# A change to a kernel

A Trainium2 kernel in raw Bass. Each change is traced through the code before it is run; then its result is given, and at the end why.

## The inputs

From the reference program:

~~~python
D_MODEL = 1024
BATCH = 1
SEQ = 512
DEPTH = 1
HG_WIDTH = D_MODEL // 2
HG_HEAD_DIM = 128
HG_HEADS = HG_WIDTH // HG_HEAD_DIM
ML_WIDTH = D_MODEL - HG_WIDTH
ML_V_DIM = 128
ML_HEADS = ML_WIDTH // ML_V_DIM
ML_QK_DIM = ML_V_DIM // 2
D_MIX = HG_WIDTH + ML_WIDTH
CONV_WIDTH = 4
D_FF = 2816
CHUNK = 64
EPS = 1e-6
SPLIT_SIZES = (HG_WIDTH, HG_WIDTH, HG_WIDTH, HG_WIDTH,
               ML_HEADS * ML_QK_DIM, ML_HEADS * ML_QK_DIM,
               ML_WIDTH, ML_WIDTH,
               ML_HEADS, ML_HEADS)
D_IN = 4 * HG_WIDTH + 2 * ML_HEADS * ML_QK_DIM + 2 * ML_WIDTH + 2 * ML_HEADS
DEPTH_2 = 2
MEM_LEN = 256
SGU_BLOCK = 128
A_GROUPS = 4
A_WIDTH = D_MODEL // 2
A_GROUP_DIM = A_WIDTH // A_GROUPS
POOL_WINDOWS = (2, 4, 8, 16)
B_WIDTH = D_MODEL // 2
B_GROUP_DIM = B_WIDTH // len(POOL_WINDOWS)
C_WIDTH = D_MODEL
CONV_K = 3
XATTN_HEADS = 4
XATTN_HEAD_DIM = D_MODEL // XATTN_HEADS
D_FF_2 = ((8 * D_MODEL // 3 + 127) // 128) * 128
FFN_CONV_K = 3
LN_EPS = 1e-5
def setup_inputs(seed=0):
    out = dict(first_inputs(seed))
    for name, value in second_inputs(seed + 1).items():
        if name != "x":
            out[name + "_2"] = value
    return out
def setup_inputs(seed=0):
    import zlib
    import numpy as np
    out = dict(_drawn_inputs(seed))
    spreads = {}
    factors = {'conv_b': 4.13,
     'sgu_ln_g_2': 6.784,
     'sgu_ln_b_2': 24.619,
     'sgu_b_2': 3.022,
     'ffn_conv_b_2': 8.0,
     'pool_scale_2': 3.492}
    for name, (base, spread) in spreads.items():
        noise = np.random.default_rng([zlib.crc32(name.encode()), seed]).standard_normal(out[name].shape)
        drawn = base * np.exp(spread * noise) if base else spread * noise
        out[name] = __import__('jax').numpy.asarray(drawn.astype(out[name].dtype))
    for name, factor in factors.items():
        out[name] = (out[name] * factor).astype(out[name].dtype)
    return out
~~~

## The kernel

This version passes the check below. Parts that the changes do not touch are left out, as marked.

~~~python
import concourse.bass as bass
from concourse import mybir
from contextlib import ExitStack
P = 128
T = 512
D = 1024
KD = D // P
FF = 2816
KF = FF // P
MEM = 256
NT = T // P
HEADS = 4
# ... lines 13 to 16 left out
SLOTS = 4
# ... lines 18 to 20 left out
OUTS = ["down0", "mixout", "down1", "about", "wo0", "down2", "cout", "wo1", "down3"]
U0, UNITS, IN0, USED0, _u, _in, _used = {}, {}, {}, {}, 0, 0, 0
for _name, _n in PHASES:
    U0[_name], UNITS[_name] = _u, _n
# ... lines 25 to 33 left out
TURN0 = {n: NT * i for i, n in enumerate(["start"] + OUTS)}
RMS_FIRST = {n: NT * i for i, n in enumerate(["down0", "mixout", "down1"])}
RMS_SECOND = {n: NT * i for i, n in enumerate(["start", "down0", "mixout"])}
# ... lines 37 to 46 left out
def build(nc, a):
    f32, f32r, u32 = mybir.dt.float32, mybir.dt.float32r, mybir.dt.uint32
    ACT, ALU, AX = mybir.ActivationFunctionType, mybir.AluOpType, mybir.AxisListType
    V, S, G = nc.vector, nc.scalar, nc.gpsimd
    ctx = ExitStack()
    with ctx:
        KB = 1024
# ... lines 54 to 58 left out
        a_hi = at("a_hi", [P, KD, T], f32r, 16 * KB)
        a_lo = at("a_lo", [P, KD, T], f32r, 32 * KB)
# ... lines 61 to 64 left out
        ident = at("ident", [P, P], f32, C0)
# ... lines 66 to 69 left out
        eps6, eps5, one, primed, eps24 = (small[:, n:n + 1] for n in range(5))
# ... lines 71 to 75 left out
        def arena(name, shape, dt, kb):
            return at(name, shape, dt, A0 + kb * KB)
# ... lines 78 to 123 left out
        gv = arena("gv", [P, NT, T], f32, 0)
        ug = arena("ug", [P, 4, T], f32, 8)
        PAD = 16
        pool = [arena(f"pool{n}", [P, 4, PAD + T], f32, 16 + 8.5 * n) for n in range(3)]
        ab_rows = arena("ab_rows", [P, 3, T], f32, 42)
        ws_t = arena("ws_t", [P, 4, P], f32, 48)
        pool_w = arena("pool_w", [P, 4, P], f32, 50)
        inv_cnt = arena("inv_cnt", [P, 4, PAD], f32, 52)
        bn = arena("bn", [P, NT, 6], f32, 52.5)
        mv4 = arena("mv4", [P, NT, 2], f32, 53)
        rs4 = arena("rs4", [P, NT], f32, 53.5)
# ... lines 135 to 140 stand in the diff
        k_mem = arena("k_mem", [P, KD, MEM], f32, 80)
        v_mem = arena("v_mem", [P, 2, D], f32, 0)
        q_at = arena("q_at", [P, KD, T], f32, 8)
# ... lines 144 to 149 stand in the diff
            return ctx.enter_context(nc.semaphore(name))
        w_loaded = [sem(f"w_loaded{s}") for s in range(SLOTS)]
        w_hi_done = sem("w_hi_done")
        w_split = sem("w_split")
        gemm_done = sem("gemm_done")
        out_used = sem("out_used")
        y_done = sem("y_done")
# ... lines 157 to 178 left out
        a_lo_tok = sem("a_lo_tok")
        a_hi_k = sem("a_hi_k")
        a_even = sem("a_even")
        a_odd = sem("a_odd")
# ... lines 183 to 191 left out
        dve_link = sem("dve_link")
        act_link = sem("act_link")
        SIG = {n: sem(n) for n in """gate_rows_mm c_columns_mm mlstm_m_mm mlstm_scores_mm mlstm_num_mm mlstm_den_mm cum_decay_mm
            keys_transposed rest_decay_mm state_add_mm level_scores_mm hgrn_out_mm attn_scores_mm probs_transposed
            attn_out_mm spatial_mm pool_mm mlstm_weight mlstm_square mlstm_rms gate_w_hi
            lb_sigmoid mconv_start mqk_ready f_row_log mlstm_v exp_neg_m
            mlstm_gate hgrn_input logf_ready cum_decay keys_fm rest_decay q_decay
            chunk_decay level_exp hgrn_square hgrn_rms sgu_v sgu_u sgu_std
# ... lines 200 to 206 left out
        def gemm_at(name, u, m=1):
            return 2 * (IN0[name] + u) + m + 1
# ... lines 209 to 216 left out
        def freed(name, u):
            kind, n = name.rstrip("0123"), int(name[-1]) if name[-1].isdigit() else 0
            if kind == "up":
                return ffn_banks, KF * n + u + 1
            if kind == "mixin":
                if u < 2:
                    return SIG["mconv_done"], 2 * u + 2
                if u < 4:
# ... lines 225 to 235 stand in the diff
        def hi_at(name, k=KD - 1):
            return GEN[name] + place(name, k) + 1
        def low_at(name, k):
            return (a_odd if k % 2 else a_even), GEN[name] // 2 + place(name, k) // 2 + 1
# ... lines 240 to 251 left out
        def _(sp):
# ... lines 253 to 329 left out
                sp.dma_start(a["out"][t], x[:, t, :]).then_inc(out_s, 16)
# ... lines 331 to 340 stand in the diff
                    gp.wait_ge(SIG["keys_decayed"], 1)
                elif l == 2:
# ... lines 343 to 346 left out
                mid = g[:, :, 0, hs - 1:hs].broadcast_to([P, HEADS * T // (2 * hs), hs])
                G.tensor_tensor(d[:, :, 1, :], g[:, :, 1, :], mid, ALU.subtract)
# ... lines 349 to 357 stand in the diff
            PARTS = ((w_hi, a_hi), (w_lo, a_hi), (w_hi, a_lo))
# ... lines 359 to 368 stand in the diff
                        last = mm(bank[:, b + m, cols], w[:, s, c0:c0 + P], act_in[:, k, cols],
                                  start=(k == 0 and j == 0), stop=(k == KD - 1 and j == 2))
                return last
            def feature_units(name, first, last):
                for u in range(first, last):
                    pe.wait_ge(w_split, U0[name] + u + 1)
                    bank_wait(name, u)
                    for m in range(2):
                        feature_tile(name, u, m, slice(0, T)).then_inc(gemm_done, 1)
            def head_units(name, gen):
                early, late = slice(0, T // 2), slice(T // 2, T)
# ... lines 380 to 397 left out
            def token_tile(name, u, t):
                s, b = (U0[name] + u) % SLOTS, 2 * (u % 2) + t // 2
                c0 = (t % 2) * 256
                for k in range(KD):
                    for j, (w, act_in) in enumerate(PARTS):
                        last = mm(bank[:, b, c0:c0 + 256], act_in[:, k, tok(t)], w[:, s, k * 256:k * 256 + 256],
                                  start=(k == 0 and j == 0), stop=(k == KD - 1 and j == 2))
                return last
            def token_units(name, first, last):
                for u in range(first, last):
                    pe.wait_ge(w_split, U0[name] + u + 1)
                    bank_wait(name, u)
                    for m in range(2):
                        token_tile(name, u, 2 * m)
                        token_tile(name, u, 2 * m + 1).then_inc(gemm_done, 1)
# ... lines 413 to 435 left out
            def down(name, f):
                n = UNITS[name]
                def part(u, t):
                    return rows_part(name, u, t, (h_hi, h_lo), lambda u: 2 * u, u == 0, u == n - 1)
# ... lines 440 to 449 left out
                for t in range(NT):
# ... lines 451 to 456 left out
                    if t == NT - 1:
                        last.then_inc(out_used, 1)
                    part(n - 1, t).then_inc(y_done, 1)
            def mix_out(name):
# ... lines 461 to 467 stand in the diff
                    pe.wait_ge(a_hi_k, hi_at(name, k + 1))
                    pe.wait_ge(*low_at(name, k))
                    pe.wait_ge(*low_at(name, k + 1))
# ... lines 471 to 489 left out
                for n, half in enumerate((order[:2], order[2:])):
                    for u in range(2):
# ... lines 492 to 500 left out
                        if n == 1:
                            last.then_inc(out_used, 1)
                ready(2)
                ready(3)
                for t in range(NT):
                    last = part(2, t)
# ... lines 507 to 534 stand in the diff
            def mlstm_rows():
# ... lines 536 to 667 left out
            def memory_unit(phase, u):
# ... lines 669 to 675 left out
                for m in range(2):
                    for k in range(KD):
                        for j, (w, src) in enumerate(((w_hi, mem_hi), (w_hi, mem_lo), (w_lo, mem_hi))):
# ... lines 679 to 681 left out
                            else:
                                ops = (src[:, k, m * P:(m + 1) * P], w[:, s, k * 256:k * 256 + 256])
                            last = mm(bank[:, b + m, 0:MEM], *ops,
# ... lines 685 to 722 stand in the diff
                    mm(bank[:, 4 + g, :], pool_w[:, g, :], pool[2][:, g, PAD:PAD + T],
# ... lines 724 to 731 stand in the diff
                    last.then_inc(SIG["spatial_mm"], 1)
# ... lines 733 to 766 left out
            mix_out("mixout")
# ... lines 768 to 791 stand in the diff
                if layer:
                    head_units("cin", "down2")
                    feature_units("cin", 2, 12)
                mix_out(name)
                for u in range(8):
                    memory_unit(f"kv{layer}", u)
# ... lines 798 to 806 stand in the diff
        @block.scalar
        def _(act):
            links = [0]
            split_to = [0]
            def link(ins):
                links[0] += 1
                ins.then_inc(act_link, 1)
                act.wait_ge(act_link, links[0])
            def split_upto(g):
                for u in range(split_to[0], min(g + 1, N_UNITS)):
                    act.wait_ge(w_loaded[u % SLOTS], 16 * (u // SLOTS + 1))
                    S.activation(w_hi[:, u % SLOTS, :], raw[:, u % SLOTS, :], ACT.Copy).then_inc(w_hi_done, 1)
                    split_to[0] = u + 1
            def prime_sqrt():
                S.activation(primed, one, ACT.Sqrt)
            def first_rms(name, t):
# ... lines 823 to 826 left out
                S.activation(stat[:, t, 0:1], stat[:, t, 0:1], ACT.Sqrt, scale=(4.0 if half else 1.0) / D,
                             bias=eps24 if half else eps6).then_inc(rms_first, 1)
# ... lines 829 to 836 left out
            def ln_root(name, t):
                act.wait_ge(ln_var, LN0[name] + t + 1)
                S.activation(stat[:, t, 2:3], stat[:, t, 1:2], ACT.Sqrt, bias=eps5).then_inc(ln_sd, 1)
            def take_turned(gen, t):
                act.wait_ge(turned, TURN0[gen] + t + 1)
                S.activation(a_hi[:, :, tok(t)], pair(turn_bank(gen, t)), ACT.Copy).then_inc(a_hi_tok, 1)
# ... lines 843 to 864 left out
            def rms_out(name, again):
                end = U0[name] + UNITS[name]
# ... lines 867 to 885 left out
                take_turned(name, 3)
# ... lines 887 to 903 stand in the diff
                split_upto(end)
# ... lines 905 to 1042 left out
            for k in range(HEADS, KD):
                S.activation(a_hi[:, k, :], mgate[:, k - HEADS, :], ACT.Copy).then_inc(a_hi_k, 1)
            for k in range(HEADS):
                act.wait_ge(SIG["hgrn_y"], k + 1)
                S.activation(a_hi[:, k, :], hgate[:, k, :], ACT.Copy).then_inc(a_hi_k, 1)
            rms_out("mixout", True)
# ... lines 1049 to 1068 stand in the diff
                split_upto(ab + u + 2)
                act.wait_ge(gemm_done, gemm_at("ab", u))
                S.activation(ug[:, 2 * (u - 4):2 * (u - 4) + 2, :], bank[:, 2 * (u % 2):2 * (u % 2) + 2, :],
                             ACT.Gelu_apprx_tanh).then_inc(SIG["sgu_u"], 1)
            for k in (4, 5, 6, 7, 0, 1, 2, 3):
                act.wait_ge(*((SIG["ab_ya"], k + 1) if k < 4 else (SIG["ab_yb"], k - 3)))
                src = ug[:, k, :] if k < 4 else pool[1][:, k - 4, PAD:PAD + T]
                S.activation(a_hi[:, k, :], src, ACT.Copy).then_inc(a_hi_k, 1)
            for layer in range(2):
                if layer == 1:
                    ci, cw = U0["cin"], VCOL["c_conv_w_2"]
                    for u in range(12):
# ... lines 1081 to 1085 left out
                        if u < 8:
                            b = 2 * (u % 2)
                            act.wait_ge(gemm_done, gemm_at("cin", u, 0))
                            if u >= 2:
                                act.wait_ge(SIG["c_product"], u - 2 + 1)
                            S.activation(cc[:, u % 2, :], bank[:, b, :], ACT.Copy).then_inc(SIG["c_gate"], 1)
# ... lines 1092 to 1100 stand in the diff
                    act.wait_ge(gemm_done, gemm_at(f"kv{layer}", u))
                    dst = k_mem[:, 2 * u:2 * u + 2, :] if u < 4 else v_mem[:, :, (u - 4) * 256:(u - 3) * 256]
                    S.activation(dst, bank[:, 2 * (u % 2):2 * (u % 2) + 2, 0:MEM], ACT.Copy).then_inc(SIG["mem_kv"], 1)
# ... lines 1104 to 1107 left out
                for u in range(8):
                    split_upto(kv + u + 2)
                    mem_out(u)
# ... lines 1111 to 1121 stand in the diff
                    if h >= 2:
# ... lines 1123 to 1147 stand in the diff
        @block.vector
        def _(dve):
            links = [0]
            split_to = [0]
            def link(ins):
                links[0] += 1
                ins.then_inc(dve_link, 1)
                dve.wait_ge(dve_link, links[0])
            def split_upto(g):
                for u in range(split_to[0], min(g + 1, N_UNITS)):
                    dve.wait_ge(w_hi_done, u + 1)
                    V.tensor_tensor(w_lo[:, u % SLOTS, :], raw[:, u % SLOTS, :], w_hi[:, u % SLOTS, :],
                                    ALU.subtract).then_inc(w_split, 1)
                    split_to[0] = u + 1
# ... lines 1162 to 1181 left out
            def add_ln(name, t):
                dve.wait_ge(y_done, Y0[name] + t + 1)
                V.scalar_tensor_tensor(x[:, t, :], x[:, t, :], ALPHA, wide(t), ALU.mult, ALU.add).then_inc(y_taken, 1)
                dve.wait_ge(y_taken, Y0[name] + t + 1)
                V.bn_stats(bnl[:, t, 0:6], x[:, t, 0:T])
                link(V.bn_stats(bnl[:, t, 6:12], x[:, t, T:D]))
                V.bn_aggr(stat[:, t, 0:2], bnl[:, t, :]).then_inc(ln_var, 1)
                dve.wait_ge(ln_var, LN0[name] + t + 1)
                link(V.scalar_tensor_tensor(ln_u[:, t % 2, :], x[:, t, :], stat[:, t, 0:1], rows_ab[:, 0, :],
                                            ALU.subtract, ALU.mult))
            def norm_ln(name, t):
                dve.wait_ge(ln_sd, LN0[name] + t + 1)
                link(V.reciprocal(stat[:, t, 3:4], stat[:, t, 2:3]))
                V.scalar_tensor_tensor(x[:, t, :], ln_u[:, t % 2, :], stat[:, t, 3:4], rows_ab[:, 1, :],
                                       ALU.mult, ALU.add).then_inc(x_tok if name != "down3" else x_final, 1)
            def low_turned(gen, t):
                dve.wait_ge(a_hi_tok, TURN0[gen] + t + 1)
                V.tensor_tensor(a_lo[:, :, tok(t)], pair(turn_bank(gen, t)), a_hi[:, :, tok(t)],
                                ALU.subtract).then_inc(a_lo_tok, 1)
# ... lines 1201 to 1221 left out
            def rms_out(name, again):
                end = U0[name] + UNITS[name]
# ... lines 1224 to 1240 left out
                    norm_rms(name, 3)
                split_upto(end + 2)
# ... lines 1243 to 1249 stand in the diff
                add_ln(name, 1)
                norm_ln(name, 1)
                if name == "down3":
# ... lines 1253 to 1284 stand in the diff
                    dve.wait_ge(SIG["mlstm_den_mm"], h)
                for s in range(NT):
                    V.tensor_scalar(mp[:, s * T + s * P:(s + 1) * T], bank[:, 4, s * P:T],
                                    ct[:, 0, s, h:h + 1], 0.0, ALU.add, ALU.min).then_inc(SIG["mlstm_arg"], 1)
# ... lines 1289 to 1462 left out
            for n in range(NT):
                dve.wait_ge(SIG["hgrn_square"], n + 1)
                ins = V.tensor_reduce(hcol[:, n, :], lev[1][:, n, :].rearrange("p (h v) -> p h v", h=HEADS), AX.X, ALU.add)
# ... lines 1466 to 1477 left out
            for h in range(HEADS):
                c0 = VCOL["hgrn_norm"] + h
                V.scalar_tensor_tensor(hgate[:, h, :], bank[:, 4 + h, :], vec[:, c0:c0 + 1], hgate[:, h, :],
                                       ALU.mult, ALU.mult).then_inc(SIG["hgrn_y"], 1)
            low_parts("mixout", lambda k: hgate[:, k, :], (0, 2))
            rms_out("mixout", True)
# ... lines 1484 to 1512 stand in the diff
                    dst = pool[1 + n % 2]
                    link(V.tensor_tensor(dst[:, g, PAD:PAD + T], src[:, g, PAD:PAD + T],
                                         src[:, g, PAD - (1 << n):PAD - (1 << n) + T], ALU.add))
                    src = dst
                first, rest = slice(PAD, 2 * PAD), slice(2 * PAD, PAD + T)
                link(V.tensor_tensor(src[:, g, first], src[:, g, first], inv_cnt[:, g, :], ALU.mult))
# ... lines 1519 to 1533 stand in the diff
                b4 = bank[:, 4 + g, :].rearrange("p (n c) -> p n c", c=P)
# ... lines 1535 to 1537 left out
                V.tensor_tensor(ug[:, g, :], ug[:, g, :], gate, ALU.mult).then_inc(SIG["ab_ya"], 1)
            low_parts("about", lambda k: ug[:, k, :], (0, 2))
            for layer in range(2):
                if layer == 1:
                    ci, cw = U0["cin"], VCOL["c_conv_w_2"]
                    for u in range(12):
# ... lines 1544 to 1556 left out
                        else:
                            j = 2 * (u - 8)
# ... lines 1559 to 1569 stand in the diff
                rows_ready(end)
# ... lines 1571 to 1573 left out
                for u in range(8):
                    split_upto(kv + u + 2)
# ... lines 1576 to 1585 stand in the diff
                    V.tensor_scalar(at_s[:, p, 1, :], at_s[:, p, 0, :], -(256.0 ** -0.5), None,
                                    ALU.mult).then_inc(SIG["attn_max"], 1)
                def divide(h):
                    p = h % 2
                    dve.wait_ge(SIG["attn_exp"], 16 * layer + 4 * h + 4)
                    link(V.reciprocal(at_s[:, p, 0, :], at_s[:, p, 2, :]))
# ... lines 1592 to 1617 stand in the diff
def kernel(**inputs):
# ... lines 1619 to 1621 left out
    def tiles(w, order):
        n = w.shape[1] // P
        w = w.reshape(KD, P, n, P).transpose(2, 1, 0, 3)[np.asarray(order)]
        return w.reshape(len(order) // 2, 2, P, KD * P).transpose(0, 2, 1, 3).reshape(-1, P, FULL)
    def columns(w, first, n):
        w = w[:, first:first + 256 * n]
        return w.reshape(KD, P, n, 256).transpose(2, 1, 0, 3).reshape(n, P, FULL)
    def weight_rows(w, order=None):
        n = w.shape[0] // (2 * P)
        w = w.reshape(n, 2, P, D).transpose(0, 2, 1, 3).reshape(n, P, FULL)
        return w if order is None else w[np.asarray(order)]
# ... lines 1633 to 1635 left out
    mix, ab, cin = i["w_mix_in"][0], i["ab_w_in_2"][0], i["c_w_in_2"][0]
    late = (2, 3, 0, 1)
    full = [tiles(i["ffn1_w_in"][0], both(0, KF)), weight_rows(i["ffn1_w_out"][0]),
            tiles(mix[:, :3584], [16, 17, 18, 19]), columns(mix, 2560, 2), tiles(mix[:, :3584], [24, 25, 26, 27]),
            columns(mix, 512, 2), columns(mix, 1024, 2),
# ... lines 1641 to 1647 stand in the diff
            full += [tiles(cin, [t for j in range(8) for t in (8 + j, 16 + j)] + list(range(8))),
# ... lines 1649 to 1662 left out
    for layer in range(2):
# ... lines 1664 to 1693 left out
~~~

## The check

Each version is built for the chip and then run in the instruction-level simulator with its race detector on. The run must end, and the outputs must be finite and agree with the reference within bounds. A version can fail by a data race, a semaphore race, a deadlock, NaN or inf, wrong values, a read of memory that it has not written, or a refusal by the build. The simulator fills memory that was never written with NaN and refuses most reads of bytes that still belong to an earlier tile.

## Change 1, to the kernel above

~~~diff
--- before.py
+++ after.py
@@ -135,6 +135,8 @@
         cc = arena("cc", [P, 2, T], f32, 0)
         ch = arena("ch", [P, 2, T], f32, 4)
         yc = arena("yc", [P, KD, T], f32, 8)
+        y_hi = arena("y_hi", [P, KD, T], f32r, 24)
+        y_lo = arena("y_lo", [P, KD, T], f32r, 40)
         mem_raw = arena("mem_raw", [P, KD, MEM], f32, 56)
         mem_hi = arena("mem_hi", [P, KD, MEM], f32r, 64)
         mem_lo = arena("mem_lo", [P, KD, MEM], f32r, 72)
@@ -144,6 +146,8 @@
         pe_at = arena("pe_at", [P, 2, NT, MEM], f32, 24)
         p_t = arena("p_t", [P, 2, 2, T], f32, 32)
         o32 = arena("o32", [P, 2, T], f32, 40)
+        o_hi = arena("o_hi", [P, KD, T], f32r, 48)
+        o_lo = arena("o_lo", [P, KD, T], f32r, 64)
         at_s = arena("at_s", [P, 2, 3, NT], f32, 44)
         bank = ctx.enter_context(nc.psum_tensor("bank", [P, 8, T], f32))
         def sem(name):
@@ -225,11 +229,9 @@
                     return SIG["mlstm_v"], u - 1
                 return (SIG["mlstm_gate"], u - 3) if u < 6 else (SIG["hgrn_input"], u - 5)
             if kind == "ab":
-                return (SIG["sgu_v"], SIG["pool_in"], SIG["sgu_u"])[u // 2], u % 2 + 1
+                return (SIG["pool_in"], SIG["sgu_v"], SIG["sgu_u"])[u // 2], u % 2 + 1
             if kind == "kv":
                 return SIG["mem_kv"], 8 * n + u + 1
-            if kind == "q":
-                return SIG["attn_q"], 4 * n + u + 1
             return (SIG["c_product"], u + 1) if u < 8 else (SIG["c_y"], u - 7)
         def place(name, k):
             return (k + HEADS) % KD if name in ("mixout", "about") else k
@@ -331,10 +333,10 @@
             sp.wait_ge(out_s, 16 * NT)
         @block.gpsimd
         def _(gp):
-            def low_odd(gen, src):
+            def low_odd(gen, src, hi=a_hi, lo=a_lo):
                 for k in (5, 7, 1, 3) if gen in ("mixout", "about") else (1, 3, 5, 7):
                     gp.wait_ge(a_hi_k, hi_at(gen, k))
-                    G.tensor_tensor(a_lo[:, k, :], src(k), a_hi[:, k, :], ALU.subtract).then_inc(a_odd, 1)
+                    G.tensor_tensor(lo[:, k, :], src(k), hi[:, k, :], ALU.subtract).then_inc(a_odd, 1)
             for l, hs in enumerate(LEVELS):
                 if l == 0:
                     gp.wait_ge(SIG["cum_decay"], 1)
@@ -349,9 +351,9 @@
                 G.tensor_tensor(d[:, :, 0, :], mid, g[:, :, 0, :], ALU.subtract).then_inc(SIG["level_diff"], 1)
             low_odd("mixout", lambda k: hgate[:, k, :] if k < HEADS else mgate[:, k - HEADS, :])
             low_odd("about", lambda k: ug[:, k, :] if k < 4 else pool[1][:, k - 4, PAD:PAD + T])
-            low_odd("wo0", lambda k: o32[:, k % 2, :])
-            low_odd("cout", lambda k: yc[:, k, :])
-            low_odd("wo1", lambda k: o32[:, k % 2, :])
+            low_odd("wo0", lambda k: o32[:, k % 2, :], o_hi, o_lo)
+            low_odd("cout", lambda k: yc[:, k, :], y_hi, y_lo)
+            low_odd("wo1", lambda k: o32[:, k % 2, :], o_hi, o_lo)
         @block.tensor
         def _(pe):
             mm = nc.tensor.matmul
@@ -359,10 +361,9 @@
             def bank_wait(name, u):
                 if u >= 2:
                     pe.wait_ge(*freed(name, u - 2))
-                elif name[0] == "q":
-                    pe.wait_ge(*freed(f"kv{name[-1]}", 6 + u))
-            def feature_tile(name, u, m, cols):
-                s, b = (U0[name] + u) % SLOTS, 2 * (u % 2)
+            def feature_tile(name, u, m, cols, b=None):
+                s = (U0[name] + u) % SLOTS
+                b = 2 * (u % 2) if b is None else b
                 for k in range(KD):
                     for j, (w, act_in) in enumerate(PARTS):
                         c0 = (m * KD + k) * P
@@ -461,7 +462,8 @@
                 def k_of(u):
                     return (2 * u + HEADS) % KD if name in ("mixout", "about") else 2 * u
                 def part(u, t):
-                    return rows_part(name, u, t, (a_hi, a_lo), k_of, u == 0, u == 3)
+                    acts = (y_hi, y_lo) if name == "cout" else (a_hi, a_lo)
+                    return rows_part(name, u, t, acts, k_of, u == 0, u == 3)
                 def ready(u):
                     pe.wait_ge(w_split, U0[name] + u + 1)
                     k = k_of(u)
@@ -507,28 +509,6 @@
                     if t == NT - 1:
                         last.then_inc(out_used, 1)
                     part(3, t).then_inc(y_done, 1)
-            def attention_out(layer):
-                name = f"wo{layer}"
-                def part(u, t):
-                    return rows_part(name, u, t, (a_hi, a_lo), lambda u: 2 * u, u == 0, u == 3)
-                for u in range(4):
-                    pe.wait_ge(w_split, U0[name] + u + 1)
-                    pe.wait_ge(a_hi_k, hi_at(name, 2 * u + 1))
-                    pe.wait_ge(*low_at(name, 2 * u))
-                    pe.wait_ge(*low_at(name, 2 * u + 1))
-                    for t in range(2):
-                        last = part(u, t)
-                        if u == 3:
-                            last.then_inc(y_done, 1)
-                pe.wait_ge(SIG["attn_o32"], 4 * layer + 4)
-                for u in range(4):
-                    last = part(u, 2)
-                last.then_inc(y_done, 1)
-                turn(name, 0)
-                turn(name, 1)
-                for u in range(4):
-                    last = part(u, 3)
-                    last.then_inc(out_used if u < 3 else y_done, 1)
             def warm(n):
                 for _ in range(n):
                     mm(bank[:, 4, 0:P], ident[:, :], ones[:, :], start=True, stop=True)
@@ -685,38 +665,95 @@
                                       start=(k == 0 and j == 0), stop=(k == KD - 1 and j == 2))
                     last.then_inc(gemm_done, 1)
             def attention(layer):
-                pe.wait_ge(*freed(f"q{layer}", 3))
-                def score_mm(h):
-                    b = 2 * (h % 2)
-                    if h >= 2:
-                        pe.wait_ge(SIG["attn_probs"], 4 * layer + h - 2 + 1)
+                qn, wn = f"q{layer}", f"wo{layer}"
+                a0 = 4 * layer
+                def queries(u, m):
+                    if m == 0:
+                        pe.wait_ge(w_split, U0[qn] + u + 1)
+                    if u:
+                        pe.wait_ge(SIG["attn_q"], 8 * layer + 2 * u - 1 + m)
+                    elif m == 0:
+                        pe.wait_ge(*freed(f"kv{layer}", 6))
+                    feature_tile(qn, u, m, slice(0, T), 0).then_inc(gemm_done, 1)
+                def scores_of(h):
+                    b = 2 + 2 * (h % 2)
+                    pe.wait_ge(SIG["attn_q"], 8 * layer + 2 * h + 2)
+                    if h == 0:
+                        pe.wait_ge(*freed(f"kv{layer}", 7))
+                    elif h >= 2:
+                        pe.wait_ge(SIG["attn_o32"], a0 + h - 1)
                     for t in range(NT):
                         for d in range(2):
                             last = mm(bank[:, b + t // 2, (t % 2) * MEM:(t % 2) * MEM + MEM],
                                       q_at[:, 2 * h + d, t * P:(t + 1) * P], k_mem[:, 2 * h + d, :],
                                       start=(d == 0), stop=(d == 1))
                     last.then_inc(SIG["attn_scores_mm"], 1)
-                score_mm(0)
-                score_mm(1)
-                for g in range(HEADS):
-                    pe.wait_ge(SIG["attn_probs"], 4 * layer + g + 1)
-                    if g:
-                        pe.wait_ge(SIG["probs_t"], 4 * layer + g)
+                def probs_turn(h):
+                    pe.wait_ge(SIG["attn_probs"], a0 + h + 1)
+                    if h:
+                        pe.wait_ge(SIG["probs_t"], a0 + h)
                     for m in range(2):
                         for t in range(NT):
-                            last = nc.tensor.transpose(bank[:, 4 + m, t * P:(t + 1) * P],
-                                                       pe_at[:, g % 2, t, m * P:(m + 1) * P], ident[:, :])
+                            last = nc.tensor.transpose(bank[:, 6 + m, t * P:(t + 1) * P],
+                                                       pe_at[:, h % 2, t, m * P:(m + 1) * P], ident[:, :])
                     last.then_inc(SIG["probs_transposed"], 1)
-                    if g + 2 < HEADS:
-                        score_mm(g + 2)
-                    pe.wait_ge(SIG["probs_t"], 4 * layer + g + 1)
-                    if g:
-                        pe.wait_ge(SIG["attn_o32"], 4 * layer + g)
+                def values_of(h):
+                    b = 2 + 2 * (h % 2)
+                    pe.wait_ge(SIG["probs_t"], a0 + h + 1)
                     for d in range(2):
                         for m in range(2):
-                            last = mm(bank[:, 6 + d, :], v_mem[:, m, (2 * g + d) * P:(2 * g + d + 1) * P],
-                                      p_t[:, g % 2, m, :], start=(m == 0), stop=(m == 1))
+                            last = mm(bank[:, b + d, :], v_mem[:, m, (2 * h + d) * P:(2 * h + d + 1) * P],
+                                      p_t[:, h % 2, m, :], start=(m == 0), stop=(m == 1))
                     last.then_inc(SIG["attn_out_mm"], 1)
+                def part(u, t):
+                    if t == 0:
+                        pe.wait_ge(w_split, U0[wn] + u + 1)
+                        pe.wait_ge(a_hi_k, hi_at(wn, 2 * u + 1))
+                        pe.wait_ge(*low_at(wn, 2 * u))
+                        pe.wait_ge(*low_at(wn, 2 * u + 1))
+                    if u == 0 and t == 0:
+                        pe.wait_ge(SIG["attn_q"], 8 * layer + 8)
+                    elif u == 0 and t < 3:
+                        pe.wait_ge(SIG["attn_o32"], a0 + 2 + t)
+                    return rows_part(wn, u, t, (o_hi, o_lo), lambda u: 2 * u, u == 0, u == 3)
+                queries(0, 0)
+                queries(0, 1)
+                queries(1, 0)
+                scores_of(0)
+                queries(1, 1)
+                queries(2, 0)
+                scores_of(1)
+                probs_turn(0)
+                queries(2, 1)
+                values_of(0)
+                queries(3, 0)
+                scores_of(2)
+                probs_turn(1)
+                queries(3, 1)
+                values_of(1)
+                part(0, 0)
+                scores_of(3)
+                probs_turn(2)
+                part(1, 0)
+                values_of(2)
+                probs_turn(3)
+                part(0, 1)
+                values_of(3)
+                part(1, 1)
+                part(2, 0)
+                part(2, 1)
+                part(3, 0).then_inc(y_done, 1)
+                part(3, 1).then_inc(y_done, 1)
+                part(0, 2)
+                part(0, 3).then_inc(out_used, 1)
+                part(1, 2)
+                part(2, 2)
+                turn(wn, 0)
+                turn(wn, 1)
+                part(3, 2).then_inc(y_done, 1)
+                part(1, 3).then_inc(out_used, 1)
+                part(2, 3).then_inc(out_used, 1)
+                part(3, 3).then_inc(y_done, 1)
             def ab_pool():
                 for g in range(4):
                     pe.wait_ge(SIG["pooled"], g + 1)
@@ -724,8 +761,8 @@
                        start=True, stop=True).then_inc(SIG["pool_mm"], 1)
             def ab_spatial():
                 pe.wait_ge(SIG["sgu_v_ready"], 1)
-                pe.wait_ge(SIG["ab_yb"], 4)
                 for g in range(4):
+                    pe.wait_ge(SIG["ab_yb"], g + 1)
                     for n in range(NT):
                         last = mm(bank[:, 4 + g, n * P:(n + 1) * P], gv[:, n, g * P:(g + 1) * P],
                                   ws_t[:, g, :], start=True, stop=True)
@@ -768,24 +805,10 @@
             head_units("up1", "mixout")
             feature_units("up1", 2, KF)
             down("down1", 1)
-            pe.wait_ge(a_lo_tok, TURN0["down1"] + 2)
-            for u in range(2):
-                pe.wait_ge(w_split, U0["ab"] + u + 1)
-                token_tile("ab", u, 0)
-                if u:
-                    turn("down1", 3)
-                token_tile("ab", u, 1)
-                if not u:
-                    turn("down1", 2)
-            for t in (2, 3):
-                pe.wait_ge(a_lo_tok, TURN0["down1"] + t + 1)
-                for u in range(2):
-                    last = token_tile("ab", u, t)
-                    if t == 3:
-                        last.then_inc(gemm_done, 2)
-            feature_units("ab", 2, 5)
+            head_units("ab", "down1")
+            token_units("ab", 2, 4)
+            feature_units("ab", 4, 6)
             ab_pool()
-            feature_units("ab", 5, 6)
             ab_spatial()
             for layer in range(2):
                 name = ("about", "cout")[layer]
@@ -798,9 +821,7 @@
                     if u < NT:
                         turn(name, u)
                 pe.wait_ge(a_lo_tok, TURN0[name] + NT)
-                feature_units(f"q{layer}", 0, 4)
                 attention(layer)
-                attention_out(layer)
                 head_units(f"up{2 + layer}", f"wo{layer}")
                 feature_units(f"up{2 + layer}", 2, KF)
                 down(f"down{2 + layer}", 2 + layer)
@@ -887,17 +908,17 @@
             def ln_out(name):
                 end = U0[name] + UNITS[name]
                 if name[0] == "w":
-                    split_upto(end - 1)
                     prime_sqrt()
                     ln_root(name, 0)
                     ln_root(name, 1)
-                    ln_root(name, 2)
+                    split_upto(end)
                     take_turned(name, 0)
                     take_turned(name, 1)
-                    split_upto(end)
+                    ln_root(name, 2)
+                    split_upto(end + 1)
                     ln_root(name, 3)
+                    take_turned(name, 2)
                     split_upto(end + 2)
-                    take_turned(name, 2)
                     take_turned(name, 3)
                     return
                 out_begins(name)
@@ -1049,20 +1070,21 @@
             up(1)
             rms_out("down1", False)
             ab = U0["ab"]
-            for u in range(2):
-                split_upto(ab + u + 2)
+            split_upto(ab + 3)
+            for u in (0, 1):
                 act.wait_ge(gemm_done, gemm_at("ab", u))
-                S.activation(gv[:, :, u * 256:(u + 1) * 256],
-                             bank[:, 2 * u:2 * u + 2, :].rearrange("p b (t c) -> p (b t) c", t=2),
-                             ACT.Gelu_apprx_tanh).then_inc(SIG["sgu_v"], 1)
+                S.activation(pool[0][:, 2 * u:2 * u + 2, PAD:PAD + T], bank[:, 2 * u:2 * u + 2, :],
+                             ACT.Copy).then_inc(SIG["pool_in"], 1)
             for u in (2, 3):
                 split_upto(ab + u + 2)
+                b = 2 * (u % 2)
                 act.wait_ge(gemm_done, gemm_at("ab", u))
-                S.activation(pool[0][:, 2 * (u - 2):2 * (u - 2) + 2, PAD:PAD + T],
-                             bank[:, 2 * (u % 2):2 * (u % 2) + 2, :], ACT.Copy).then_inc(SIG["pool_in"], 1)
-                if u == 2:
-                    act.wait_ge(SIG["sgu_stats"], 4)
-                    S.activation(rs4[:, :], mv4[:, :, 1], ACT.Sqrt, bias=eps5).then_inc(SIG["sgu_std"], 1)
+                S.activation(gv[:, :, (u - 2) * 256:(u - 1) * 256],
+                             bank[:, b:b + 2, :].rearrange("p b (t c) -> p (b t) c", t=2),
+                             ACT.Gelu_apprx_tanh).then_inc(SIG["sgu_v"], 1)
+            act.wait_ge(SIG["sgu_stats"], 4)
+            S.activation(rs4[:, :], mv4[:, :, 1], ACT.Sqrt, bias=eps5).then_inc(SIG["sgu_std"], 1)
+            split_upto(ab + 6)
             act.wait_ge(mem_in, 16)
             S.activation(mem_hi[:, :, :], mem_raw[:, :, :], ACT.Copy).then_inc(SIG["mem_hi_done"], 1)
             for u in (4, 5):
@@ -1092,9 +1114,10 @@
                         if u == 9:
                             act.wait_ge(mem_in, 32)
                             S.activation(mem_hi[:, :, :], mem_raw[:, :, :], ACT.Copy).then_inc(SIG["mem_hi_done"], 1)
-                    act.wait_ge(SIG["c_y"], 4)
-                    for k in range(KD):
-                        S.activation(a_hi[:, k, :], yc[:, k, :], ACT.Copy).then_inc(a_hi_k, 1)
+                        if u >= 8:
+                            act.wait_ge(SIG["c_y"], u - 7)
+                            for k in (2 * u - 16, 2 * u - 15):
+                                S.activation(y_hi[:, k, :], yc[:, k, :], ACT.Copy).then_inc(a_hi_k, 1)
                 end = ("about", "cout")[layer]
                 kv = U0[f"kv{layer}"]
                 def mem_out(u):
@@ -1111,11 +1134,10 @@
                     if u < NT:
                         take_turned(end, u)
                 q0 = U0[f"q{layer}"]
-                for u in range(4):
-                    split_upto(q0 + u + 2)
-                    act.wait_ge(gemm_done, gemm_at(f"q{layer}", u))
-                    S.activation(q_at[:, 2 * u:2 * u + 2, :], bank[:, 2 * (u % 2):2 * (u % 2) + 2, :],
-                                 ACT.Copy).then_inc(SIG["attn_q"], 1)
+                w0 = U0[f"wo{layer}"]
+                def queries_out(u, m):
+                    act.wait_ge(gemm_done, gemm_at(f"q{layer}", u, m))
+                    S.activation(q_at[:, 2 * u + m, :], bank[:, m, :], ACT.Copy).then_inc(SIG["attn_q"], 1)
                 scale = 256.0 ** -0.5
                 def exps(h):
                     act.wait_ge(SIG["attn_max"], 4 * layer + h + 1)
@@ -1123,25 +1145,42 @@
                         act.wait_ge(SIG["probs_transposed"], 4 * layer + h - 1)
                     for t in range(NT):
                         S.activation(pe_at[:, h % 2, t, :],
-                                     bank[:, 2 * (h % 2) + t // 2, (t % 2) * MEM:(t % 2) * MEM + MEM],
+                                     bank[:, 2 + 2 * (h % 2) + t // 2, (t % 2) * MEM:(t % 2) * MEM + MEM],
                                      ACT.Exp, scale=scale, bias=at_s[:, h % 2, 1, t:t + 1],
                                      accum_out=at_s[:, h % 2, 2, t:t + 1]).then_inc(SIG["attn_exp"], 1)
                 def transposed(g):
                     act.wait_ge(SIG["probs_transposed"], 4 * layer + g + 1)
-                    S.activation(p_t[:, g % 2, :, :], bank[:, 4:6, :], ACT.Copy).then_inc(SIG["probs_t"], 1)
-                exps(0)
-                exps(1)
-                transposed(0)
-                for g in range(HEADS):
-                    if g + 2 < HEADS:
-                        exps(g + 2)
-                    if g + 1 < HEADS:
-                        transposed(g + 1)
-                    if g < 2:
-                        split_upto(U0[f"wo{layer}"] + 2 + g)
+                    S.activation(p_t[:, g % 2, :, :], bank[:, 6:8, :], ACT.Copy).then_inc(SIG["probs_t"], 1)
+                def out_high(g):
                     act.wait_ge(SIG["attn_o32"], 4 * layer + g + 1)
                     for d in range(2):
-                        S.activation(a_hi[:, 2 * g + d, :], o32[:, d, :], ACT.Copy).then_inc(a_hi_k, 1)
+                        S.activation(o_hi[:, 2 * g + d, :], o32[:, d, :], ACT.Copy).then_inc(a_hi_k, 1)
+                queries_out(0, 0)
+                split_upto(q0 + 2)
+                queries_out(0, 1)
+                queries_out(1, 0)
+                split_upto(q0 + 3)
+                exps(0)
+                queries_out(1, 1)
+                queries_out(2, 0)
+                split_upto(w0)
+                transposed(0)
+                exps(1)
+                queries_out(2, 1)
+                split_upto(w0 + 1)
+                out_high(0)
+                queries_out(3, 0)
+                transposed(1)
+                exps(2)
+                queries_out(3, 1)
+                split_upto(w0 + 2)
+                out_high(1)
+                transposed(2)
+                exps(3)
+                split_upto(w0 + 3)
+                transposed(3)
+                out_high(2)
+                out_high(3)
                 ln_out(f"wo{layer}")
                 up(2 + layer)
                 ln_out(f"down{2 + layer}")
@@ -1243,7 +1282,8 @@
                 low_turned(name, 3)
             def ln_out(name):
                 end = U0[name] + UNITS[name]
-                split_upto(end if name[0] == "d" else end - 1)
+                if name[0] == "d":
+                    split_upto(end)
                 rows_ready(name)
                 add_ln(name, 0)
                 norm_ln(name, 0)
@@ -1253,32 +1293,26 @@
                     for t in (2, 3):
                         add_ln(name, t)
                         norm_ln(name, t)
-                elif name[0] == "d":
-                    low_turned(name, 0)
-                    add_ln(name, 2)
-                    norm_ln(name, 2)
+                    return
+                if name[0] == "w":
+                    split_upto(end)
+                low_turned(name, 0)
+                if name[0] == "w":
                     low_turned(name, 1)
-                    add_ln(name, 3)
-                    split_upto(end + 1)
-                    norm_ln(name, 3)
-                    low_turned(name, 2)
-                    split_upto(end + 2)
-                    low_turned(name, 3)
-                else:
-                    add_ln(name, 2)
-                    norm_ln(name, 2)
-                    low_turned(name, 0)
+                add_ln(name, 2)
+                norm_ln(name, 2)
+                if name[0] == "d":
                     low_turned(name, 1)
-                    split_upto(end)
-                    add_ln(name, 3)
-                    norm_ln(name, 3)
-                    split_upto(end + 2)
-                    low_turned(name, 2)
-                    low_turned(name, 3)
-            def low_parts(gen, srcs, ks=(0, 2, 4, 6)):
+                add_ln(name, 3)
+                split_upto(end + 1)
+                norm_ln(name, 3)
+                low_turned(name, 2)
+                split_upto(end + 2)
+                low_turned(name, 3)
+            def low_parts(gen, srcs, ks, hi=a_hi, lo=a_lo):
                 for k in ks:
                     dve.wait_ge(a_hi_k, hi_at(gen, k))
-                    V.tensor_tensor(a_lo[:, k, :], srcs(k), a_hi[:, k, :], ALU.subtract).then_inc(a_even, 1)
+                    V.tensor_tensor(lo[:, k, :], srcs(k), hi[:, k, :], ALU.subtract).then_inc(a_even, 1)
             def mlstm_args(h):
                 dve.wait_ge(SIG["mlstm_m_mm"], h + 1)
                 if h:
@@ -1484,29 +1518,12 @@
             up(1)
             rms_out("down1", False)
             ab = U0["ab"]
-            for u in range(2):
-                split_upto(ab + u + 2)
-            dve.wait_ge(SIG["sgu_v"], 2)
-            for t in range(NT):
-                link(V.bn_stats(bn[:, t, :], gv[:, t, :]))
-                V.bn_aggr(mv4[:, t, :], bn[:, t, :]).then_inc(SIG["sgu_stats"], 1)
-            split_upto(ab + 4)
-            dve.wait_ge(SIG["pool_in"], 2)
-            split_upto(ab + 5)
+            split_upto(ab + 3)
             for n in range(3):
                 V.memset(pool[n][:, :, 0:PAD], 0.0)
-            dve.wait_ge(SIG["sgu_std"], 1)
-            link(V.reciprocal(rs4[:, :], rs4[:, :]))
-            for t in range(NT):
-                ins = V.tensor_scalar(gv[:, t, :], gv[:, t, :], mv4[:, t, 0:1], rs4[:, t:t + 1], ALU.subtract, ALU.mult)
-            link(ins)
             for n in range(4):
                 dve.wait_ge(ab_in[n], 16)
-            link(V.tensor_tensor(gv[:, :, :], gv[:, :, :], ab_rows[:, 0:1, :].broadcast_to([P, NT, T]), ALU.mult))
-            V.memset(ws_t[64:128, :, 0:64], 0.0)
-            V.tensor_tensor(gv[:, :, :], gv[:, :, :], ab_rows[:, 1:2, :].broadcast_to([P, NT, T]),
-                            ALU.add).then_inc(SIG["sgu_v_ready"], 1)
-            split_upto(ab + 6)
+            dve.wait_ge(SIG["pool_in"], 2)
             for g in range(4):
                 src = pool[0]
                 for n in range(g + 1):
@@ -1519,15 +1536,31 @@
                 V.tensor_tensor(pool[2][:, g, first], src[:, g, first], pool[0][:, g, first], ALU.subtract)
                 V.scalar_tensor_tensor(pool[2][:, g, rest], src[:, g, rest], 1.0 / (2 << g), pool[0][:, g, rest],
                                        ALU.mult, ALU.subtract).then_inc(SIG["pooled"], 1)
+                if g == 1:
+                    split_upto(ab + 4)
+            split_upto(ab + 5)
+            dve.wait_ge(SIG["sgu_v"], 2)
+            for t in range(NT):
+                link(V.bn_stats(bn[:, t, :], gv[:, t, :]))
+                V.bn_aggr(mv4[:, t, :], bn[:, t, :]).then_inc(SIG["sgu_stats"], 1)
+            dve.wait_ge(SIG["sgu_std"], 1)
+            link(V.reciprocal(rs4[:, :], rs4[:, :]))
+            for t in range(NT):
+                ins = V.tensor_scalar(gv[:, t, :], gv[:, t, :], mv4[:, t, 0:1], rs4[:, t:t + 1], ALU.subtract, ALU.mult)
+            link(ins)
+            link(V.tensor_tensor(gv[:, :, :], gv[:, :, :], ab_rows[:, 0:1, :].broadcast_to([P, NT, T]), ALU.mult))
+            V.memset(ws_t[64:128, :, 0:64], 0.0)
+            V.tensor_tensor(gv[:, :, :], gv[:, :, :], ab_rows[:, 1:2, :].broadcast_to([P, NT, T]),
+                            ALU.add).then_inc(SIG["sgu_v_ready"], 1)
+            split_upto(ab + 6)
+            dve.wait_ge(SIG["mem_hi_done"], 1)
+            V.tensor_tensor(mem_lo[:, :, :], mem_raw[:, :, :], mem_hi[:, :, :], ALU.subtract).then_inc(SIG["mem_lo_done"], 1)
+            split_upto(ab + 7)
             for g in range(4):
                 dve.wait_ge(SIG["pool_mm"], g + 1)
                 c0 = VCOL["pool_scale_2"] + g
                 V.tensor_scalar(pool[1][:, g, PAD:PAD + T], bank[:, 4 + g, :], vec[:, c0:c0 + 1], None,
                                 ALU.mult).then_inc(SIG["ab_yb"], 1)
-            dve.wait_ge(SIG["mem_hi_done"], 1)
-            V.tensor_tensor(mem_lo[:, :, :], mem_raw[:, :, :], mem_hi[:, :, :], ALU.subtract).then_inc(SIG["mem_lo_done"], 1)
-            split_upto(ab + 7)
-            dve.wait_ge(SIG["sgu_u"], 2)
             low_parts("about", lambda k: pool[1][:, k - 4, PAD:PAD + T], (4, 6))
             for g in range(4):
                 dve.wait_ge(SIG["spatial_mm"], g + 1)
@@ -1559,11 +1592,11 @@
                             dve.wait_ge(gemm_done, gemm_at("cin", u))
                             V.tensor_tensor(yc[:, j:j + 2, :], yc[:, j:j + 2, :], bank[:, b:b + 2, :],
                                             ALU.mult).then_inc(SIG["c_y"], 1)
+                            low_parts("cout", lambda k: yc[:, k, :], (j,), y_hi, y_lo)
                         if u == 10:
                             dve.wait_ge(SIG["mem_hi_done"], 2)
                             V.tensor_tensor(mem_lo[:, :, :], mem_raw[:, :, :], mem_hi[:, :, :],
                                             ALU.subtract).then_inc(SIG["mem_lo_done"], 1)
-                    low_parts("cout", lambda k: yc[:, k, :])
                 end = ("about", "cout")[layer]
                 kv = U0[f"kv{layer}"]
                 split_upto(kv + 1)
@@ -1576,10 +1609,9 @@
                     if u < NT:
                         low_turned(end, u)
                 q0 = U0[f"q{layer}"]
-                for u in range(4):
-                    split_upto(q0 + u + 2)
+                w0 = U0[f"wo{layer}"]
                 def score_max(h):
-                    p, b = h % 2, 2 * (h % 2)
+                    p, b = h % 2, 2 + 2 * (h % 2)
                     dve.wait_ge(SIG["attn_scores_mm"], 4 * layer + h + 1)
                     link(V.tensor_reduce(at_s[:, p, 0, :], bank[:, b:b + 2, :].rearrange("p b (t m) -> p (b t) m", t=2),
                                          AX.X, ALU.max))
@@ -1592,26 +1624,36 @@
                     V.tensor_tensor(pe_at[:, p, :, :], pe_at[:, p, :, :],
                                     at_s[:, p, 0, :].unsqueeze(2).broadcast_to([P, NT, MEM]),
                                     ALU.mult).then_inc(SIG["attn_probs"], 1)
-                score_max(0)
-                score_max(1)
-                divide(0)
-                divide(1)
                 wo = f"wo{layer}"
-                for g in range(HEADS):
-                    if g + 2 < HEADS:
-                        dve.wait_ge(SIG["attn_probs"], 4 * layer + g + 1)
-                        score_max(g + 2)
-                        divide(g + 2)
+                def out_copy(g):
+                    b = 2 + 2 * (g % 2)
                     dve.wait_ge(SIG["attn_out_mm"], 4 * layer + g + 1)
                     if g:
                         dve.wait_ge(*low_at(wo, 2 * g - 2))
                         dve.wait_ge(*low_at(wo, 2 * g - 1))
-                    V.tensor_copy(o32[:, :, :], bank[:, 6:8, :]).then_inc(SIG["attn_o32"], 1)
-                    dve.wait_ge(a_hi_k, hi_at(wo, 2 * g))
-                    V.tensor_tensor(a_lo[:, 2 * g, :], o32[:, 0, :], a_hi[:, 2 * g, :],
-                                    ALU.subtract).then_inc(a_even, 1)
-                    if g < 2:
-                        split_upto(U0[wo] + 2 + g)
+                    V.tensor_copy(o32[:, :, :], bank[:, b:b + 2, :]).then_inc(SIG["attn_o32"], 1)
+                split_upto(q0 + 2)
+                score_max(0)
+                split_upto(q0 + 3)
+                divide(0)
+                split_upto(w0)
+                score_max(1)
+                divide(1)
+                out_copy(0)
+                split_upto(w0 + 1)
+                low_parts(wo, lambda k: o32[:, k % 2, :], (0,), o_hi, o_lo)
+                score_max(2)
+                divide(2)
+                out_copy(1)
+                split_upto(w0 + 2)
+                low_parts(wo, lambda k: o32[:, k % 2, :], (2,), o_hi, o_lo)
+                score_max(3)
+                divide(3)
+                split_upto(w0 + 3)
+                out_copy(2)
+                low_parts(wo, lambda k: o32[:, k % 2, :], (4,), o_hi, o_lo)
+                out_copy(3)
+                low_parts(wo, lambda k: o32[:, k % 2, :], (6,), o_hi, o_lo)
                 ln_out(wo)
                 up(2 + layer)
                 ln_out(f"down{2 + layer}")
@@ -1641,7 +1683,7 @@
             tiles(mix[:, :3584], [0, 1, 2, 3]), tiles(mix[:, :3584], [12, 13, 14, 15]),
             weight_rows(i["w_mix_out"][0], late),
             tiles(i["ffn2_w_in"][0], both(0, KF)), weight_rows(i["ffn2_w_out"][0]),
-            columns(ab, 512, 2), tiles(ab, [8, 9, 10, 11, 0, 1, 2, 3]), weight_rows(i["ab_w_out_2"][0], late)]
+            tiles(ab, [8, 9, 10, 11]), columns(ab, 512, 2), tiles(ab, [0, 1, 2, 3]), weight_rows(i["ab_w_out_2"][0], late)]
     for layer in range(2):
         wkv = i["xa_wkv_2"][layer]
         if layer:
~~~

### Trace

1. The hunks, in the diff's order.
 - Buffers: `y_hi` at 24 to 40 KB, `y_lo` at 40 to 56, `o_hi` at 48 to 64, `o_lo` at 64 to 80, all arena aliases.
 - `freed`: "ab" order becomes pool_in, sgu_v, sgu_u; the "q" case goes.
 - Pool `low_odd`: takes `hi`, `lo`; wo0, cout and wo1 use the new buffers.
 - PE `bank_wait` and `feature_tile` (optional `b`); `mix_out` reads y for cout; `attention_out` is removed.
 - PE `attention`: queries in banks 0-1, scores and values in 2-5, transposes in 6-7, wo parts interleaved.
 - PE `ab_spatial` waits per g; the ab phase uses `head_units`, `token_units(2,4)`, `feature_units(4,6)`.
 - ACT: `ln_out` order, ab evacuation, `y_hi` copies inside the cin loop, attention order.
 - DVE: `ln_out`, `low_parts`, ab order (pool before sgu, memsets earlier, sgu_u wait gone), cin low parts, attention order.
 - Host: ab weights become `tiles [8..11]`, `columns 512`, `tiles [0..3]`.

2. Arena overlap. A [P,8,512] 4-byte tensor takes 16 KB, as placed. `y_hi`/`y_lo` (24 to 56) touch neither `yc` (8 to 24) nor `mem_raw` (56 to 64). `pe_at`, `p_t`, `o32` and `at_s` later reuse 24 to 45, written behind attention matmuls that follow `mix_out` on PE. MATMULs complete in program order by the Trainium skill's TensorE page, so the y reads are over. `o_hi`/`o_lo` cover `mem_raw`, `mem_hi` and `mem_lo`. `out_high(0)` waits attn_o32, which follows values_of(0) on PE, after every memory unit. This closes. The load of the second mem_raw is in left-out SP lines.

3. Query banks. `queries(u, m)` uses bank m and waits `8 * layer + 2 * u - 1 + m`. For u=1, m=0 that is 1, the copy of (0,0); for u=3, m=1 it is 6, the copy of (2,1). Both match. `scores_of(3)` needs attn_q 8 and, on banks 4-5, attn_o32 2, the copy of head 1. `values_of(h)` reuses its score banks after probs_t, which follows divide(h) and so the exps. Closed.

4. Is the attention order a cycle? ACT: exps(0) needs max 0, which needs scores 0, which needs attn_q 2, issued earlier. scores_of(1) needs qo(1,1), after exps(0). probs_turn(0) needs divide(0), which needs exps(0). ACT transposed(0) then exps(1); DVE score_max(1) comes before them without needing transposed(0). PE scores_of(2) needs attn_q 6 (ACT after exps(1)) and out_copy(0) (DVE after divide(1)); both proceed. part(0,0) needs attn_q 8, after exps(2), whose scores are issued. part(1,0) needs out_high(1) and k=2,3 low parts, which do not need part(1,0). probs_turn(3) needs divide(3); scores_of(3) is earlier on PE. No cycle in the middle or at the end.

5. wo banks. part(0,0) waits attn_q 8 (banks 0-1). part(0,1) waits attn_o32 a0+3, head 2 out of banks 2-3. part(0,2) waits a0+4, head 3 out of 4-5. part(0,3) has no own wait, but values_of(3) already waited probs_t a0+4, so banks 6-7 are read. y_done comes on (3,0), (3,1), (3,2), (3,3), each last of its t; out_used comes on (0,3), (1,3), (2,3), the last use of each unit. Counts agree with the removed block.

6. Removed `dve.wait_ge(SIG["attn_probs"]...)` before score_max(g+2). Can score_max(2) overwrite `at_s[:, 0, 0]` while divide(0) reads it? score_max(2) waits scores 3; PE waited attn_probs 1 in probs_turn(0) earlier. For h=3, probs_turn(1) precedes scores_of(3). Closed.

7. ln_out for wo. ACT: roots 0 and 1, `split_upto(end)` (needs part(0,3), before any turn on PE), take 0 and 1, root 2. DVE: norm 1, split end, low 0 and 1, add 2. PE reaches part(3,2) after turns 0 and 1, which need only norms 0 and 1. No cycle. The interior of `head_units` is left out.

8. cin. ACT copies k=0,1 after c_y 1 and DVE then does `low_parts(..., (0,))`; the last trip is k=6,7 after c_y 4. hi_at("cout", k) counts ascending k, matching. The DVE read of `yc` after its own write is covered by a_hi_k, which follows c_y.

9. ab values and counts. Units 2 and 3 are token units, with banks 0-1 and 2-3 freed by pool_in 1 and 2; units 4 and 5 are freed by sgu_v 1 and 2. ACT writes `gv[:, :, (u - 2) * 256:...]`, 0 to 512. Host order matches. PE feature 5 needs split ab+5, done by DVE after its pool loop, and that loop needs no ab_pool. Fine.

10. Removed wait on sgu_u 2. DVE reads `ug` in the gate loop. Before it, `low_parts("about", ..., (4, 6))` waits a_hi_k, whose ACT copies follow both Gelu activations in ACT's strict FIFO. `link(ins)` after the four tensor_scalars relies on the same last-of-queue reasoning. Closed.

11. Moved memsets. DVE now runs:
 `split_upto(ab + 3)`, `V.memset(pool[n][:, :, 0:PAD], 0.0)` for n=0,1,2, then `dve.wait_ge(ab_in[n], 16)`, `dve.wait_ge(SIG["pool_in"], 2)`, then `V.tensor_tensor(dst[:, g, PAD:PAD + T], src[:, g, PAD:PAD + T], src[:, g, PAD - (1 << n):...], ALU.add)`.
 At g=0, n=0 the third operand starts at column 15 of pool[0], one of the 16 columns just cleared. Is the clear known complete? The memsets carry no then_inc. ab_in counts DMAs. pool_in counts ACT copies that wait gemm_at("ab", 0 and 1), whose weights are split by DVE before the memsets. No other engine waits on anything DVE signals after them, so neither wait can imply their completion.

12. Did the old order close it? Yes: after the memsets came `link(V.reciprocal(rs4...))` and further links, each waiting on a later DVE completion, before the pool loop. The new order puts those links after it. The first link now present is on the reading instruction itself.

13. Does engine order suffice? The skill's VectorE page says the DRAIN does not make a same-engine read-after-write safe without a semaphore, though it measured one intervening op as removing the stale read. Two memsets intervene for pool[0], so silicon would probably return zeros. The ordering is still absent. The surrounding code waits its own engine for such reads: `dve.wait_ge(y_taken, ...)` after its own update, the waits on ln_var, and `link` in every pool step. A race detector would therefore see a memset write and a read of the same bytes that nothing orders.

14. Per-g `ab_spatial`: bank 4+g is written after ab_yb g+1, DVE's read of that bank. Other banks differ, so no collision.

15. Weighing. Attention and cin close by their counts. The unordered pair memset pool[0] pad and the first shifted add exists on every schedule and is the first fault met. No deadlock was found on the printed lines. The forecast is a data race on the pool padding; the remaining doubt is whether the detector accepts queue order with intervening ops.

Verdict before the run: it fails with a data race (chance of passing: 14 in 100).

### Result

The version failed with a data race.

~~~text
RaceCondition: Single-core race (core 0)
READ(pool0_113) without proper synchronization with prior op WRITE(pool0_113) which is DVE instruction #432, but this READ is only synchronized with DVE instructions through #430.
Prior Instruction I-15593 : DVE Memset out=[dt.float32@pool0_113_set:[[2112, 128], [528, 4], [1, 16]]] mode=Const constant=0 
Current Instruction I-15601 : DVE TensorTensor wait:S[pool_in]>=2 out=[dt.float32@pool1_114_set+16:[[2112, 128], [1, 512]]] in=[dt.float32@pool0_113_set+16:[[2112, 128], [1, 512]], dt.float32@pool0_113_set+15:[[2112, 128], [1, 512]]] op=AluOpType.add  update:S[dve_link]++1
~~~

## Trying a fix

Step 11 found it: Memset #432 clears the `pool0_113` pad that I-15601 reads from column 15, while DVE is synchronized only through #430. The last of the three memsets needs a `link`; it completes behind the others, so its wait also covers the pads of `pool[1]` and `pool[2]`.

~~~diff
--- before.py
+++ after.py
@@ -1521,5 +1521,6 @@
             split_upto(ab + 3)
             for n in range(3):
-                V.memset(pool[n][:, :, 0:PAD], 0.0)
+                ins = V.memset(pool[n][:, :, 0:PAD], 0.0)
+            link(ins)
             for n in range(4):
                 dve.wait_ge(ab_in[n], 16)
~~~

The wait on `dve_link` follows the third memset, so all three clears are complete before the first shifted add. `link` counts its own increments, so later waits keep their numbers, and nothing but DVE's own queue is needed to satisfy it. The risk is a fault hidden behind this one: `o_hi` covers `mem_raw`, whose second load is not printed, and the attention order has not yet been reached. The printed counts close, so passing is likelier. Chance of passing: 80 in 100.

The patched version passed the check.

The run confirms the `link` after the clears, and the check met no further fault behind it; the patched version was not run on a chip. The patch cures the fault and keeps every reordering of the change. DVE now waits for the last clear before it waits on `ab_in`. The later waits on `dve_link` do not keep their numbers: each asks for one more than before, and `links[0]` keeps it in step with its increment. The forecast's risk about `mem_raw` rested on SP lines that are not printed; the passing run did not show it.

## Why change 1 failed

The rule comes from the message: a read needs a wait or an explicit drain that covers the earlier DVE write, even on the same queue. Before the change, `link(V.reciprocal(rs4[:, :], rs4[:, :]))` and further links stood between the clears and the pool loop.

On a chip, the Trainium skill's VectorE page says that the DRAIN is no fence, but that one intervening DVE op removed the measured stale read. Two clears intervene here, so likely only the checker objects (not run).

The trace in hindsight. The forecast before the run was right. Steps 11 and 12 decided it, by finding no wait that covers the clears and the first link on the reading add itself.

Step 11 has one overbroad phrase: "No other engine waits on anything DVE signals after them". PE does wait on `SIG["pooled"]`, which DVE raises after the clears. The true fact is that DVE signals nothing between the clears and the first add. The conclusion stands.

Step 15's doubt, whether the detector accepts queue order with ops between, is settled: it does not. The patched version's pass settles the attention and cin orders for the simulator only. Steps 5, 7 and 8 lean on left-out parts: `rows_part`, `turn` and `GEN`.

To carry over. When a write on the Vector engine is moved, look for a wait, between it and its first reader, that covers the completion of that write or of a later Vector instruction; waits on DMA or ACT counts serve only if they depend on such a completion.
